# A change to a kernel

A Trainium2 kernel in raw Bass. Each change is traced through the code before it is run; then its result is given, and at the end why.

## The inputs

From the reference program:

~~~python
D_MODEL = 1024
BATCH = 1
SEQ = 256
DEPTH = 2
DEC_BATCH = 1
DEC_SEQ = 32
PAST_LEN = 512
CHUNK = 64
MIX_WIDTH = D_MODEL
C_CONV = MIX_WIDTH // 2
CONV_WIDTH = 31
N_HEADS = 8
HEAD_DIM = (MIX_WIDTH - C_CONV) // N_HEADS
ATT_WIDTH = N_HEADS * HEAD_DIM
N_IDX_HEADS = 8
IDX_DIM = 64
MAX_TOPK = 256
Q_BLOCK = 128
D_FF = 2816
ROPE_THETA = 10000.0
EPS = 1e-6
ATT_SCALE = HEAD_DIM ** -0.5
IDX_SCALE = IDX_DIM ** -0.5
IDX_HEAD_SCALE = N_IDX_HEADS ** -0.5
IN_COLS = 2 * C_CONV + 3 * ATT_WIDTH + N_IDX_HEADS * IDX_DIM + IDX_DIM + N_IDX_HEADS
kernel_name = 'hymba_conformer_dsa_stream_step'
_drawn_inputs = setup_inputs
def setup_inputs(seed: int = 0) -> dict:
    key = jax.random.key(seed)
    ks = jax.random.split(key, 24)
    f32 = jnp.float32
    def nrm(k, shape, scale):
        return jax.random.normal(k, shape, f32) * scale
    def gain(k, shape):
        return 1.0 + 0.02 * jax.random.normal(k, shape, f32)
    return {
        'x_prompt': nrm(ks[0], (BATCH, SEQ, D_MODEL), 1.0),
        'x_sample': nrm(ks[1], (DEC_BATCH, DEC_SEQ, D_MODEL), 1.0),
        'cache_k': nrm(ks[2], (DEPTH, DEC_BATCH, PAST_LEN, N_HEADS, HEAD_DIM), 1.0),
        'cache_v': nrm(ks[3], (DEPTH, DEC_BATCH, PAST_LEN, N_HEADS, HEAD_DIM), 1.0),
        'cache_kidx': nrm(ks[4], (DEPTH, DEC_BATCH, PAST_LEN, IDX_DIM), 1.0),
        'state_conv': nrm(ks[5], (DEPTH, DEC_BATCH, CONV_WIDTH - 1, C_CONV), 0.5),
        'ffn1_norm_pre': gain(ks[6], (DEPTH, D_MODEL)),
        'ffn1_norm_post': gain(ks[7], (DEPTH, D_MODEL)),
        'ffn1_w_up': nrm(ks[8], (DEPTH, D_MODEL, 2 * D_FF), D_MODEL ** -0.5),
        'ffn1_w_down': nrm(ks[9], (DEPTH, D_FF, D_MODEL), D_FF ** -0.5),
        'mix_norm_pre': gain(ks[10], (DEPTH, D_MODEL)),
        'mix_norm_post': gain(ks[11], (DEPTH, D_MODEL)),
        'w_in': nrm(ks[12], (DEPTH, D_MODEL, IN_COLS), D_MODEL ** -0.5),
        'conv_w': nrm(ks[13], (DEPTH, CONV_WIDTH, C_CONV), CONV_WIDTH ** -0.5),
        'conv_b': nrm(ks[14], (DEPTH, C_CONV), 0.02),
        'conv_ln_g': gain(ks[15], (DEPTH, C_CONV)),
        'conv_ln_b': nrm(ks[16], (DEPTH, C_CONV), 0.02),
        'w_out': nrm(ks[17], (DEPTH, MIX_WIDTH, D_MODEL), MIX_WIDTH ** -0.5),
        'ffn2_norm_pre': gain(ks[18], (DEPTH, D_MODEL)),
        'ffn2_norm_post': gain(ks[19], (DEPTH, D_MODEL)),
        'ffn2_w_up': nrm(ks[20], (DEPTH, D_MODEL, 2 * D_FF), D_MODEL ** -0.5),
        'ffn2_w_down': nrm(ks[21], (DEPTH, D_FF, D_MODEL), D_FF ** -0.5),
    }
def setup_inputs(seed=0):
    import zlib
    import numpy as np
    out = dict(_drawn_inputs(seed))
    spreads = {}
    factors = {'ffn2_norm_pre': 3.009, 'ffn2_norm_post': 3.907}
    for name, (base, spread) in spreads.items():
        noise = np.random.default_rng([zlib.crc32(name.encode()), seed]).standard_normal(out[name].shape)
        drawn = base * np.exp(spread * noise) if base else spread * noise
        out[name] = __import__('jax').numpy.asarray(drawn.astype(out[name].dtype))
    for name, factor in factors.items():
        out[name] = (out[name] * factor).astype(out[name].dtype)
    return out
~~~

## The kernel

This version passes the check below. Parts that the changes do not touch are left out, as marked.

~~~python
from contextlib import ExitStack
import numpy as np
import concourse.bass as bass
from concourse import mybir
F32 = mybir.dt.float32
F32R = mybir.dt.float32r
ALU = mybir.AluOpType
ACT = mybir.ActivationFunctionType
P = 128
D = 1024
SEQ = 256
DEC = 32
T = SEQ + DEC
# ... lines 14 to 23 left out
HEADS = 8
HD = 64
# ... lines 26 to 36 left out
TOK = [(0, 128), (128, 128), (256, 32)]
# ... lines 38 to 46 left out
WIDX = HD + HEADS
# ... lines 48 to 52 left out
QUAD = P // 4
# ... lines 54 to 59 left out
PROJ_BANK = (0, 0, 0, 4, 0, 4)
INDEX_BANKS = (2, 3, 7, 6)
PARTS = (8, 8, 6)
QI, A, G, Q, K, V = 0, 4, 8, 12, 16, 20
# ... lines 64 to 71 left out
def build(nc, ins, consts, outs):
    (y_prompt, y_sample, prompt_k, prompt_v, prompt_ki, prompt_conv,
     sample_k, sample_v, sample_ki, sample_conv) = outs
    with ExitStack() as ctx:
# ... lines 76 to 78 left out
        at = [0]
        def sb(name, shape, dt=F32):
            size = int(np.prod(shape[1:])) * 4
            t = nc.alloc_sbuf_tensor_at(name, list(shape), dt, offset=BASE + at[0])
            at[0] += (size + 31) // 32 * 32
            assert at[0] <= SIZE - 64, (name, at[0])
            return t
        def sem(name):
            return ctx.enter_context(nc.semaphore(name))
        raw = sb("raw", [P, 2, 8, STRIP])
        whi = sb("whi", [P, 4, 8, P], F32R)
        wlo = sb("wlo", [P, 4, 8, P], F32R)
        x = sb("x", [P, KD, T])
        hh = sb("hh", [P, KD, T], F32R)
        hl = sb("hl", [P, KD, T], F32R)
# ... lines 94 to 99 stand in the diff
        root = sb("root", [P, T])
        rinv = sb("rinv", [P, T])
# ... lines 102 to 107 stand in the diff
        ghi = sb("ghi", [P, KF * T], F32R)
        glo = sb("glo", [P, KF * T], F32R)
        g_end = at[0]
        proj_at = at[0]
        proj = sb("proj", [P, 24 * T])
        ident = sb("ident", [P, P])
        ones = sb("ones", [P, P])
        swap = sb("swap", [P, P])
        cosT = sb("cosT", [P, T])
        sinT = sb("sinT", [P, T])
# ... lines 118 to 121 left out
        wiT = sb("wiT", [WIDX, T])
        wrow = sb("wrow", [P, 3 * HEADS])
        rcol = sb("rcol", [P, 3])
        rtok = sb("rtok", [P, 3])
        wS = sb("wS", [P, 2])
        wdiag = sb("wdiag", [P, 2, DEC])
        stack = sb("stack", [P, DEC])
# ... lines 129 to 136 left out
        at[0] = g_at
# ... lines 138 to 142 left out
        ropa = sb("ropa", [P, 3, T])
        ropb = sb("ropb", [P, 3, T])
        kc_at = at[0]
        kc = sb("kc", [P, 4, CC])
        at[0] = kc_at
# ... lines 148 to 153 left out
        at[0] = g_at
        sqx = sb("sqx", [P, KD, T])
        at[0] = rel_at
        prob = sb("prob", [P, 2, SKEYS])
        at[0] = ropa_at
# ... lines 159 to 161 left out
        at[0] = g_at
        pairT = sb("pairT", [P, 4, 384])
        assert at[0] <= rel_at
        at[0] = proj_at
# ... lines 166 to 168 left out
        at[0] = proj_at + QI * T * 4
        rep.append(sb("rep1", [P, 4, 2, SPAN]))
        assert at[0] <= proj_at + Q * T * 4
        at[0] = proj_at + Q * T * 4
        kidx = sb("kidx", [P, 4, 2 * HD])
        wtail = sb("wtail", [P, KD, WIDX])
        assert at[0] <= proj_at + K * T * 4
        at[0] = proj_at + K * T * 4
# ... lines 177 to 179 left out
        assert at[0] <= proj_at + V * T * 4
        at[0] = proj_at + V * T * 4
        wthi = sb("wthi", [P, KD, WIDX], F32R)
        wtlo = sb("wtlo", [P, KD, WIDX], F32R)
        assert at[0] <= proj_at + 24 * T * 4
# ... lines 185 to 190 stand in the diff
        at[0] = g_at
        xrow = sb("xrow", [P, 3, D])
        fill = sb("fill", [P, 512], F32R)
        gain0 = sb("gain0", [KD, P])
        par0 = sb("par0", [P, KD])
        sqx0 = sb("sqx0", [P, KD, T])
        assert at[0] <= g_end
        ps = ctx.enter_context(nc.psum_tensor("ps", [P, 8 * 512], F32))
        def bank(b, rows=slice(0, P), lo=0, n=T):
            return ps[rows, 512 * b + lo:512 * b + lo + n]
# ... lines 201 to 214 left out
        hi_ready = sem("hi_ready")
        lo_ready = sem("lo_ready")
# ... lines 217 to 223 left out
        root_ready = sem("root_ready")
        r_ready = sem("r_ready")
# ... lines 226 to 239 left out
        proj_saved = sem("proj_saved")
# ... lines 241 to 250 left out
        rope_mm = sem("rope_mm")
        rope_prod = sem("rope_prod")
        rope_done = sem("rope_done")
        rope_turned = sem("rope_turned")
        maskS_ready = sem("maskS_ready")
# ... lines 256 to 261 stand in the diff
        kiTs_ready = sem("kiTs_ready")
        lgS_done = sem("lgS_done")
        scoreS_saved = sem("scoreS_saved")
        lg_done = sem("lg_done")
# ... lines 266 to 322 left out
        def _(sp):
            def load(q, wait, src, n=8):
                sp.wait_ge(lo_ready, wait)
                sp.dma_start(raw[:, q, 0:n, :], src).then_inc(loaded[q], 16)
# ... lines 327 to 342 left out
            def replicate(b):
                for j in range(4):
                    for g in range(4):
                        sp.dma_start(rep[b][QUAD * j:QUAD * (j + 1), g, :, :],
                                     ext[QUAD * g:QUAD * (g + 1), 2 * b:2 * b + 2, j:j + SPAN]).then_inc(rep_in[b], 16)
# ... lines 348 to 435 left out
        def _(act):
            n_chain = [0]
            def link(ins_):
                n_chain[0] += 1
                ins_.then_inc(act_chain, 1)
                act.wait_ge(act_chain, n_chain[0])
# ... lines 442 to 461 left out
            def post_root(s, half_step):
                k = 4.0 if half_step else 1.0
                act.wait_ge(ss_done, s + 1)
                act.activation(rcol[:], ps[:].rearrange("p (b n) -> p b n", b=8)[:, 5:8, 0], ACT.Sqrt,
                               bias=epsc[:, 1:2] if half_step else epsc[:, 0:1], scale=k / D).then_inc(root_ready, 1)
            def save_y(s, c, b, slot, unit, scale=1.0):
# ... lines 468 to 470 left out
                act.activation(y[:, bass.ds(c * T, T)], bank(b), ACT.Copy, scale=scale).then_inc(y_saved, 1)
            def sqrt_table():
                link(act.activation(stat[:, 80:81], epsc[:, 0:1], ACT.Sqrt))
            def ffn(f, s):
                u = ffn_unit(f)
                def up_step(i, first):
# ... lines 477 to 486 left out
                    for j in range(2):
                        split_quad(u + 4, i, 2 + j)
                        act.wait_ge(gt_ready, KF * f + 2 * i + j + 1)
                        act.activation(ghi[:, bass.ds((2 * i + j) * T, T)], gt[:, j * T:(j + 1) * T],
                                       ACT.Copy).then_inc(ghi_ready, 1)
# ... lines 492 to 494 left out
                if f == 0:
                    act.wait_ge(par_T, 2)
                    act.activation(par[:], bank(4, n=120), ACT.Copy).then_inc(par_ready, 1)
                    act.wait_ge(taps_T, 1)
                    act.activation(tap4[:], bank(5, n=DEPTH * GROUPS * TQ), ACT.Copy).then_inc(par_ready, 1)
                sqrt_table()
                ud = u + U_UP
                def last_hi_part(unit, half):
# ... lines 503 to 506 left out
                    act.activation(whi[:, 3, k, :], raw[:, 1, k, P:2 * P],
                                   ACT.Copy).then_inc(hi_ready if half else last_hi, 1)
# ... lines 509 to 518 left out
                def save_x(n):
                    half, tt = divmod(n, 3)
                    act.wait_ge(xT_done, n + 1)
                    act.activation(xout[:, tt, half * 512:(half + 1) * 512], bank(OUT_BANK_X[n], n=512),
                                   ACT.Copy).then_inc(xrow_ready, 1)
# ... lines 524 to 536 left out
                if f % 2 == 0:
                    act.wait_ge(tail_in, 16 * (f // 2 + 1))
                    act.activation(wthi[:], wtail[:], ACT.Copy).then_inc(tail_hi, 1)
# ... lines 540 to 543 left out
            def save_rows(m, c):
                if c in (1, 2):
                    tt = c - 1
                    act.wait_ge(krow_T, 3 * m + tt + 1)
                    act.activation(krow[:, tt, :], bank(tt, n=CC), ACT.Copy).then_inc(krow_ready, 1)
                if c == 3:
                    act.wait_ge(krow_T, 3 * m + 3)
                    act.activation(krow[0:DEC, 2, :], bank(2, slice(64, 64 + DEC), n=CC), ACT.Copy).then_inc(krow_ready, 1)
                if c in (4, 5):
                    g = c - 4
                    act.wait_ge(crow_T, 2 * m + g + 1)
                    act.activation(crow[:, g, :], bank(2, slice(32 * g, 32 * g + HIST), n=CC), ACT.Copy).then_inc(crow_ready, 1)
            def save_cached(m, c):
                if c != 3:
                    return
                act.wait_ge(kidx_T, m + 1)
                act.activation(kiTs[:, 0:PAST], bank(7, n=PAST), ACT.Copy).then_inc(kiTs_ready, 1)
            def mixer(m, s):
# ... lines 562 to 568 stand in the diff
                if m:
# ... lines 570 to 593 stand in the diff
                act.wait_ge(st_T, m + 1)
                act.activation(ext[:, :, HIST + SEQ:HIST + SEQ + HIST],
                               bank(4, n=CT * HIST).rearrange("p (c t) -> p c t", c=CT), ACT.Copy).then_inc(st_ready, 1)
                for n, hp in enumerate((1, 2, 3, 0)):
                    act.wait_ge(kcT_done, 4 * m + n + 1)
                    act.activation(kTs[:, hp, 0:PAST], bank(4 + hp, n=PAST), ACT.Copy).then_inc(kTs_ready, 1)
# ... lines 600 to 602 left out
                split_next(G)
# ... lines 604 to 612 left out
                def turn_halves(k):
                    s = (5 + k) % 3
                    act.wait_ge(rope_prod, 2 * (13 * m + 5 + k) + 1)
                    act.wait_ge(rope_done, 13 * m + max(5, 3 + k))
                    for j in range(4):
                        last = act.activation(ropa[QUAD * j:QUAD * (j + 1), s, :],
                                              ropb[QUAD * (j ^ 1):QUAD * ((j ^ 1) + 1), s, :], ACT.Copy,
                                              scale=1.0 if j % 2 else -1.0)
# ... lines 621 to 635 left out
                def save_sample_keys(hp):
                    act.wait_ge(rope_done, 13 * m + 9 + hp + 1)
                    act.activation(kTs[:, hp, PAST:SKEYS], proj[:, (K + hp) * T + SEQ:(K + hp + 1) * T],
                                   ACT.Copy).then_inc(kTs_ready, 1)
# ... lines 640 to 664 left out
                def save_pT(n):
                    act.wait_ge(pT_done, 10 * m + n + 1)
                    if n < 2:
                        act.activation(probT[:, n, 0:512], bank(0, n=512), ACT.Copy)
                        act.activation(probT[0:DEC, n, 512:640], bank(1, slice(0, DEC), n=P),
                                       ACT.Copy).then_inc(pT_ready, 1)
                    else:
                        if n >= 6:
                            act.wait_ge(pv_done, 10 * m + 3 * (n // 2) - 6)
                        act.activation(pairT[:, n % 4, :], bank(0, n=384), ACT.Copy).then_inc(pT_ready, 1)
                def scale_sample(n):
                    act.wait_ge(pv_done, 10 * m + (1, 4)[n])
                    act.wait_ge(p_ready, 10 * m + n + 1)
                    act.activation(attS[:, n, :], bank(3, lo=HD * n, n=HD), ACT.Copy,
                                   scale=stat[:, 8 * n + 6:8 * n + 7]).then_inc(attS_ready, 1)
                def save_att_sample():
                    act.wait_ge(attS_T, m + 1)
                    act.activation(y[:, 4 * T:8 * T].rearrange("p (c t) -> p c t", c=4)[:, :, SEQ:T],
                                   bank(3, lo=P, n=P).rearrange("p (c t) -> p c t", c=4), ACT.Copy).then_inc(att_saved, 1)
                def save_att(hp):
                    act.wait_ge(pv_done, 10 * m + (3, 6, 8, 10)[hp])
                    act.activation(y[:, (4 + hp) * T:(4 + hp) * T + SEQ], bank(2 + hp % 2, n=SEQ),
                                   ACT.Copy).then_inc(att_saved, 1)
# ... lines 688 to 739 left out
                for ct in range(CT):
                    act.wait_ge(cn_ready, 4 * m + ct + 1)
                    link(act.activation(y[:, ct * T:(ct + 1) * T], y[:, ct * T:(ct + 1) * T], ACT.Silu,
                                        bias=par[:, cvec(2, m, ct):cvec(2, m, ct) + 1],
                                        scale=par[:, cvec(1, m, ct):cvec(1, m, ct) + 1]))
# ... lines 745 to 789 left out
        def _(dve):
            n_chain = [0]
            def link(ins_):
                n_chain[0] += 1
                ins_.then_inc(dve_chain, 1)
                dve.wait_ge(dve_chain, n_chain[0])
            def split_lo(unit, raw_slot, split_slot, half, n=8):
                dve.wait_ge(hi_ready, unit + 1)
                cols = slice(half * P, (half + 1) * P)
                dve.tensor_tensor(wlo[:, split_slot, 0:n, :], raw[:, raw_slot, 0:n, cols],
                                  whi[:, split_slot, 0:n, :].bitcast(F32), ALU.subtract).then_inc(lo_ready, 1)
# ... lines 801 to 831 left out
            def residual(s, g, hq_next, g_next, last=None):
                if s == 0:
                    dve.wait_ge(par_ready, 3)
                dve.wait_ge(root_ready, 2 * s + 2)
# ... lines 836 to 841 left out
                dve.tensor_scalar(old, x[:, 0, :], par[:, g_next:g_next + 1], None, ALU.mult).then_inc(dve_chain, 1)
# ... lines 843 to 847 left out
                def gained(c):
                    if c >= 2:
                        dve.wait_ge(x_ready, 8 * (s + 1) + c - 1)
                    dve.scalar_tensor_tensor(out=upd[:, (c % 2) * T:(c % 2 + 1) * T], in0=y[:, c * T:(c + 1) * T],
                                             scalar=par[:, g + c:g + c + 1], in1=bank(6, lo=8),
                                             op0=ALU.mult, op1=ALU.mult).then_inc(dve_chain, 1)
                    n_chain[0] += 1
                    chain[c] = n_chain[0]
                def add(c):
                    dve.wait_ge(dve_chain, chain[c])
                    dve.tensor_tensor(x[:, c, :], x[:, c, :], upd[:, (c % 2) * T:(c % 2 + 1) * T],
                                      ALU.add).then_inc(x_ready, 1)
                gained(0)
                dve.wait_ge(dve_chain, max(chain[0], old_ready))
                dve.scalar_tensor_tensor(out=hh[:, 0, :], in0=upd[:, 0:T], scalar=par[:, g_next:g_next + 1], in1=old,
                                         op0=ALU.mult, op1=ALU.add).then_inc(hh_ready, 1)
# ... lines 864 to 875 left out
            def ffn(f, s, g, hq_next, g_next):
                u = ffn_unit(f)
                def up_step(i, first):
# ... lines 879 to 884 left out
                    for j in range(2):
                        dve.wait_ge(w_used, u + 4 * i + j + 1)
                        dve.tensor_tensor(sil[:, j * T:(j + 1) * T], bank(b0[j]), rinv[:], ALU.mult).then_inc(gr_ready, 1)
# ... lines 888 to 894 left out
                    for j in range(2):
# ... lines 896 to 898 left out
                        dve.tensor_tensor(gt[:, j * T:(j + 1) * T], bank(b0[2 + j]), rinv[:],
                                          ALU.mult).then_inc(up_ready, 1)
                        dve.wait_ge(up_ready, KF * f + 2 * i + j + 1)
                        dve.wait_ge(silu_ready, KF * f + 2 * i + j + 1)
                        dve.tensor_tensor(gt[:, j * T:(j + 1) * T], gt[:, j * T:(j + 1) * T],
                                          sil[:, j * T:(j + 1) * T], ALU.mult).then_inc(gt_ready, 1)
# ... lines 905 to 911 left out
                def down_step(i, last):
                    for d in range(2):
                        for j in range(6):
# ... lines 915 to 919 left out
                            if jj < 12 or i == 0 or not (last or jj == 15):
                                split_lo(ud + 12 * i + jj, r % 2, jj % 4, half, PARTS[r % 3] if jj < 12 else 8)
# ... lines 922 to 925 left out
                down_step(1, f == 2 * DEPTH - 1)
                last = None
                if f < 2 * DEPTH - 1:
                    last = (ffn_unit(f + 1) if f % 2 else mix_unit(f // 2), f + 1)
# ... lines 930 to 948 stand in the diff
                    dve.wait_ge(rope_done, 13 * m + 3 + k)
                    dve.tensor_tensor(ropb[:, (5 + k) % 3, :], bank(b), sinR[:], ALU.mult).then_inc(rope_prod, 1)
                    dve.tensor_tensor(bank(b), bank(b), cosR[:], ALU.mult).then_inc(rope_prod, 1)
                def qk_total(k):
                    b = PROJ_BANK[(Q + k) // 4] + k % 4
                    dve.wait_ge(rope_prod, 2 * (13 * m + 6 + k))
                    dve.wait_ge(rope_turned, 8 * m + k + 1)
                    dve.tensor_tensor(proj[:, (Q + k) * T:(Q + k + 1) * T], bank(b), ropa[:, (5 + k) % 3, :],
                                      ALU.add).then_inc(rope_done, 1)
                def glu_gate(k):
                    dve.wait_ge(w_used, u + G + k + 1)
                    dve.tensor_tensor(bank(k), bank(k), rinv[:], ALU.mult).then_inc(glu_r, 1)
                def glu_close(k):
                    dve.wait_ge(sig_ready, 4 * m + k + 1)
                    link(dve.tensor_tensor(bank(k), bank(k), rinv[:], ALU.mult))
                    dve.wait_ge(proj_saved, 8 * m + k + 1)
                    a = proj[:, (A + k) * T:(A + k + 1) * T]
                    dve.tensor_tensor(ext[:, k, HIST:HIST + SEQ], bank(k, n=SEQ), a[:, 0:SEQ], ALU.mult)
                    dve.tensor_tensor(ext[:, k, EXT - DEC:EXT], bank(k, lo=SEQ, n=DEC), a[:, SEQ:T],
                                      ALU.mult).then_inc(u_ready, 1)
                mine = {}
                def top_round(r):
# ... lines 971 to 973 left out
                    for pick in range(2):
                        for rows, a, b, o in lists:
                            if o in mine:
                                dve.wait_ge(dve_chain, mine[o])
                            if pick == 0:
                                ins_ = dve.max(m8[rows, o:o + 8], score[rows, a:b])
                            else:
                                ins_ = dve.match_replace(score[rows, a:b], m8[rows, o:o + 8], score[rows, a:b], TAKEN)
                            ins_.then_inc(dve_chain, 1)
                            n_chain[0] += 1
                            mine[o] = n_chain[0]
                if m == 0:
                    dve.wait_ge(const_in, 16 * 4)
                else:
# ... lines 988 to 1018 stand in the diff
                        dve.wait_ge(rel_used, 8 * m + h)
                    for a, b, w0 in ((0, P, 0), (P, 384, 8)):
                        src = bank(INDEX_BANKS[h % 4], lo=a, n=b - a)
                        w = wrow[:, w0 + h:w0 + h + 1]
                        if h == 0:
                            last = dve.tensor_scalar(score[:, a:b], src, w, None, ALU.mult)
                        else:
                            last = dve.scalar_tensor_tensor(out=score[:, a:b], in0=src, scalar=w,
                                                            in1=score[:, a:b], op0=ALU.mult, op1=ALU.add)
# ... lines 1028 to 1055 left out
                dve.tensor_scalar(maskS[0:DEC, :], score[0:DEC, 384:928], TAKEN, NEG,
                                  ALU.not_equal, ALU.mult).then_inc(maskS_ready, 1)
# ... lines 1058 to 1060 left out
                def softmax_max(n):
# ... lines 1062 to 1074 left out
                    dve.tensor_scalar(stat[:, c + 2:c + 2 + k], stat[:, c:c + k], -1.0, None,
                                      ALU.mult).then_inc(max_ready, 1)
# ... lines 1077 to 1104 left out
                for tt, (t0, n) in enumerate(TOK):
                    dve.wait_ge(vrow_T, 3 * m + tt + 1)
                    dve.tensor_scalar(vrow[0:n, tt, :], bank(1 + tt, slice(0, n), n=CC), rtok[0:n, tt:tt + 1], None,
                                      ALU.mult).then_inc(vrow_ready, 1)
# ... lines 1109 to 1150 left out
                for ct in range(CT):
                    yc = y[:, ct * T:(ct + 1) * T]
                    dve.tensor_tensor(yc, yc, cinv[:], ALU.mult).then_inc(cn_ready, 1)
# ... lines 1154 to 1174 left out
            def head_hl(c):
                dve.wait_ge(hh_ready, c + 1)
                dve.wait_ge(x_ready, c + 1)
                dve.scalar_tensor_tensor(out=hl[:, c, :], in0=x[:, c, :], scalar=par0[:, c:c + 1],
                                         in1=hh[:, c, :].bitcast(F32), op0=ALU.mult, op1=ALU.subtract).then_inc(hl_ready, 1)
# ... lines 1180 to 1204 left out
            for n in range(6):
                half, tt = divmod(n, 3)
# ... lines 1207 to 1209 left out
                dve.scalar_tensor_tensor(out=piece, in0=bank(OUT_BANK_Y[n], n=512), scalar=rcol[:, tt:tt + 1],
                                         in1=piece, op0=ALU.mult, op1=ALU.add).then_inc(yrow_ready, 1)
        @block.gpsimd
        def _(pool):
            def split_lo(unit, raw_slot, split_slot, half):
                pool.wait_ge(hi_ready, unit + 1)
                cols = slice(half * P, (half + 1) * P)
                pool.tensor_tensor(wlo[:, split_slot, :, :], raw[:, raw_slot, :, cols],
                                   whi[:, split_slot, :, :].bitcast(F32), ALU.subtract).then_inc(lo_ready, 1)
            def step(u0, i):
                for rel in range(4):
                    split_lo(u0 + 4 * i + rel, rel // 2, rel, rel % 2)
            pool.memset(taprow[:], 0.0).then_inc(taprow_zero, 1)
            pool.wait_ge(taprow_zero, 1)
            pool.wait_ge(lo_ready, 4)
            for l in range(DEPTH):
                for q in range(TQ):
                    n = min(4, TAPS - 4 * q)
                    pool.dma_start(taprow[q:P:TQ, l, 0:n * QUAD].rearrange("g (j c) -> g j c", c=QUAD),
                                   ins["conv_w"][l, 4 * q:4 * q + n, :].rearrange("j (g c) -> g j c",
                                                                                  c=QUAD)).then_inc(taps_in, 16)
            for name, dst in (("swap", swap), ("cosT", cosT), ("sinT", sinT), ("stack", stack)):
                pool.dma_start(dst[:], consts[name]).then_inc(const_in, 16)
            def conv_weights(m, ct):
# ... lines 1234 to 1236 left out
                eye = stack[:].rearrange("p (o c) -> p o c", o=1).to_broadcast([P, 4 * TQ, QUAD])
                tap = tap4[:, n:n + 4 * TQ].rearrange("p (n o) -> p n o", o=1).to_broadcast([P, 4 * TQ, QUAD])
                pool.tensor_tensor(wconv[:, ct % 2, :, :], eye, tap, ALU.mult).then_inc(wconv_ready, 1)
            for m in range(DEPTH):
                u = mix_unit(m)
                if m == 0:
                    pool.wait_ge(par_ready, 3)
                    pool.wait_ge(const_in, 16 * 4)
# ... lines 1245 to 1251 stand in the diff
                pool.tensor_tensor(cosR[:], cosT[:], rinv[:], ALU.mult).then_inc(cos_ready, 1)
                pool.tensor_tensor(sinR[:], sinT[:], rinv[:], ALU.mult).then_inc(cos_ready, 1)
                with pool.Fori(1, 6) as i:
                    step(u + 4, i)
# ... lines 1256 to 1258 left out
        def _(pe):
            def triple(out, slot, k, hi, lo, start, stop):
# ... lines 1261 to 1263 left out
            def sum_squares(s):
                pe.wait_ge(accx_ready, s + 1)
                pe.matmul(bank(6), ones[:], accx[:], start=True, stop=True).then_inc(sx_done, 1)
# ... lines 1267 to 1315 left out
            def first_step(u0, hq, banks, order=range(KD), s=None, m=None, halves=None, merged=MERGED):
                if halves is None:
                    pe.wait_ge(lo_ready, u0 + 4)
                else:
                    pe.wait_ge(lo_ready, u0 + 3)
# ... lines 1321 to 1323 left out
                for n, k in enumerate(order[:merged]):
                    if halves is not None and n == 4:
                        pe.wait_ge(lo_ready, u0 + 4)
# ... lines 1327 to 1333 left out
                    if m is not None:
                        tail(k)
                if m is not None:
# ... lines 1337 to 1339 left out
                    last.then_inc(tail_done, 1)
                for rel in range(4):
                    for n, k in enumerate(order[merged:], merged):
                        if rel == 0:
# ... lines 1344 to 1350 stand in the diff
                for rel in range(4):
                    if second and f % 2 and rel < 3:
                        if rel < 2:
                            pe.wait_ge(krow_ready, 3 * (f // 2) + rel + 1)
                        else:
                            pe.wait_ge(crow_ready, 2 * (f // 2) + 2)
                    pe.wait_ge(lo_ready, u + 4 * i + rel + 1)
# ... lines 1358 to 1362 left out
            def turn_x(n):
                half, tt = divmod(n, 3)
# ... lines 1365 to 1372 left out
            def down_step(f, s, i, first):
                ud = ffn_unit(f) + U_UP
                for d in range(2):
                    for part in range(3):
                        for col in range(2):
                            j = 6 * d + 2 * part + col
                            pe.wait_ge(lo_ready, ud + 12 * i + j + 1)
# ... lines 1380 to 1405 left out
            def head_step():
# ... lines 1407 to 1410 left out
                def first_parts(rel):
# ... lines 1412 to 1417 left out
                    pe.wait_ge(lo_ready, rel + 1)
# ... lines 1419 to 1433 left out
                for rel in range(2, 4):
                    pe.wait_ge(lo_ready, rel + 1)
# ... lines 1436 to 1439 left out
            def ffn(f, s, hq):
# ... lines 1441 to 1447 left out
                if f == 0:
                    pe.wait_ge(par_in, 16 * 9)
                    pe.transpose(bank(4, n=120), prow[:], ident[0:120, 0:120]).then_inc(par_T, 1)
# ... lines 1451 to 1457 left out
            def mixer(m, s, hq):
                u = mix_unit(m)
                def in_part(j, b, ks):
                    for k in ks:
                        last = triple(bank(b), j % 4, k, hh[:, k, :], hl[:, k, :], k == 0, k == KD - 1)
                    if ks[-1] == KD - 1:
                        last.then_inc(w_used, 1)
# ... lines 1465 to 1473 stand in the diff
                        pe.wait_ge(rel_used, 8 * m + h0 - 2)
                    for lo, n, keys in ((0, P, P), (P, SEQ, SEQ)):
                        for h in heads:
                            r = slice((h % 2) * HD, (h % 2 + 1) * HD)
                            q0 = (QI + h // 2) * T + lo
                            last = pe.matmul(bank(INDEX_BANKS[h % 4], lo=lo, n=n), proj[r, q0:q0 + P], kiT[r, 0:keys],
                                             start=True, stop=True)
                            if lo:
                                last.then_inc(lg_done, 1)
                def sample_logits():
# ... lines 1484 to 1489 stand in the diff
                            o = slice(32 * j, 32 * j + 32)
                            q = proj[r, (QI + h // 2) * T + SEQ:(QI + h // 2 + 1) * T]
                            pe.matmul(bank(b, o, n=PAST), q, kiTs[r, 0:PAST], start=True, stop=True)
                            last = pe.matmul(bank(b + 1, o, n=DEC), q, kiTs[r, PAST:SKEYS], start=True, stop=True)
                        last.then_inc(lgS_done, 1)
                def sample_scores():
                    pe.wait_ge(wrow_ready, m + 1)
                    for g in range(2):
                        for j in range(4):
                            last = pe.matmul(bank(4, slice(DEC * j, DEC * (j + 1)), n=STRIP_S), wdiag[:, g, :],
                                             relS[:, g, STRIP_S * j:STRIP_S * (j + 1)], start=(g == 0), stop=(g == 1))
                    last.then_inc(scoreS_done, 1)
                first_step(u, hq, (0, 1, 2, 3), s=s, m=m, halves=2 * m + 1)
                pe.wait_ge(rope_prod, 2 * (13 * m + 1))
                for half in range(2):
                    o = bank(5, slice(half * HD, (half + 1) * HD))
# ... lines 1506 to 1535 stand in the diff
                in_unit(A + 2, 2)
                pe.wait_ge(rel_used, 8 * m + 6)
                in_unit(A + 3, 3)
                pe.wait_ge(scoreS_saved, m + 1)
                pe.wait_ge(rel_used, 8 * m + 8)
                pe.wait_ge(state_in, 16 * (m + 1))
                for ct in range(CT):
                    last = pe.transpose(bank(4, lo=HIST * ct, n=HIST), statein[:, ct * P:(ct + 1) * P],
                                        ident[0:HIST, 0:HIST])
# ... lines 1545 to 1552 left out
                for k in range(4):
                    pe.wait_ge(proj_saved, 8 * m + k + 1)
# ... lines 1555 to 1563 left out
                pe.wait_ge(rope_done, 13 * m + 6)
                in_unit(V, 4)
                pe.wait_ge(rope_done, 13 * m + 7)
                in_unit(V + 1, 5)
                def conv(ct, half):
                    b = 5 + 2 * (ct % 2)
                    if half == 0:
                        pe.wait_ge(rep_in[ct // 2], 256 * (m + 1))
                        pe.wait_ge(wconv_ready, 4 * m + ct + 1)
                        if ct < 2:
                            pe.wait_ge(proj_saved, 8 * m + 6 + 2 * ct)
# ... lines 1575 to 1583 left out
                def conv_mean():
# ... lines 1585 to 1588 left out
                    pe.matmul(bank(5), ones[:], accx[:], start=False, stop=True).then_inc(mu_done, 1)
                def conv_var():
# ... lines 1591 to 1593 left out
                    pe.matmul(bank(7), ones[:], accx[:], start=False, stop=True).then_inc(csq_used, 1)
# ... lines 1595 to 1603 left out
                def logits_pair(n):
                    if n == 2:
                        pe.wait_ge(proj_saved, 8 * m + 7)
# ... lines 1607 to 1742 left out
            for n in range(6):
                half, tt = divmod(n, 3)
# ... lines 1745 to 1760 left out
def shape_constants():
# ... lines 1762 to 1766 left out
    swap = np.zeros((P, P), f)
# ... lines 1768 to 1772 left out
    return {"ident": np.eye(P, dtype=f), "swap": swap, "stack": np.tile(np.eye(DEC, dtype=f), (4, 1)),
# ... lines 1774 to 1791 left out
~~~

## The check

Each version is built for the chip and then run in the instruction-level simulator with its race detector on. The run must end, and the outputs must be finite and agree with the reference within bounds. A version can fail by a data race, a semaphore race, a deadlock, NaN or inf, wrong values, a read of memory that it has not written, or a refusal by the build. The simulator fills memory that was never written with NaN and refuses most reads of bytes that still belong to an earlier tile. The race detector takes semaphore waits and drains, with what follows from them, as order. Queue order serves between TensorE's matmuls and transposes, except in the row-tile case below; on another engine it does not order a compute instruction's write after an earlier compute instruction's read, whatever the distance. It also counts as data races, when nothing orders them, two engines on one PSUM bank and 32-partition quadrant, reads included; two matmuls from different row tiles of one tiling mode into one bank and quadrant; and two Pool instructions in which different Q7 cores both read or both write the same 16 partitions, the cores being counted from each operand's start partition. A wait on an engine's compute instruction covers its earlier compute instructions. Most reads of SBUF or PSUM bytes last written under another tensor's name are refused, padding included.

## Change 1, to the kernel above

~~~diff
--- before.py
+++ after.py
@@ -94,6 +94,7 @@
         y = sb("y", [P, KD * T])
         cinv = sb("cinv", [P, T])
         accx = sb("accx", [P, T])
+        sq_at = at[0]
         sq = sb("sq", [P, 2, T])
         ysq = sb("ysq", [P, 2 * T])
         acc = sb("acc", [P, T])
@@ -102,6 +103,7 @@
         shared_a = at[0]
         upd = sb("upd", [P, 2 * T])
         tail_at = at[0]
+        sil_at = at[0]
         sil = sb("sil", [P, 2 * T])
         gt = sb("gt", [P, 2 * T])
         g_at = at[0]
@@ -185,6 +187,11 @@
         at[0] = proj_at + G * T * 4
         xout = sb("xout", [P, 3, D])
         assert at[0] <= proj_at + 24 * T * 4
+        at[0] = sq_at
+        sinQI = sb("sinQI", [P, 4, T])
+        at[0] = sil_at
+        turnQI = sb("turnQI", [P, 4, T])
+        assert at[0] <= g_at
         at[0] = shared_a
         probT = sb("probT", [P, 2, 640])
         assert at[0] <= g_at
@@ -256,6 +263,10 @@
         maskS_copied = sem("maskS_copied")
         wi_T = sem("wi_T")
         wrow_ready = sem("wrow_ready")
+        wtok_ready = sem("wtok_ready")
+        wS_ready = sem("wS_ready")
+        index_turned = sem("index_turned")
+        last_turned = sem("last_turned")
         relS_ready = sem("relS_ready")
         scoreS_done = sem("scoreS_done")
         kidx_T = sem("kidx_T")
@@ -562,7 +573,7 @@
                 u = mix_unit(m)
                 def save_proj(k, n):
                     act.wait_ge(w_used, u + k + 1)
-                    act.activation(proj[:, k * T:(k + 1) * T], bank(PROJ_BANK[k // 4] + k % 4),
+                    act.activation(proj[:, k * T:(k + 1) * T], bank(7 if k == A else PROJ_BANK[k // 4] + k % 4),
                                    ACT.Copy).then_inc(proj_saved, 1)
                 def split_next(k):
                     split_quad(u + 4, k // 4, k % 4)
@@ -570,24 +581,38 @@
                     act.wait_ge(late_out, 16 * 4 * m)
                 act.wait_ge(tail_done, m + 1)
                 act.activation(wiT[HD:WIDX, :], bank(4, slice(HD, WIDX)), ACT.Copy).then_inc(tail_saved, 1)
+                def turn_index(k):
+                    act.wait_ge(rope_prod, 2 * (13 * m + 1 + k) + 1)
+                    for j in range(4):
+                        last = act.activation(turnQI[QUAD * j:QUAD * (j + 1), k, :],
+                                              sinQI[QUAD * (j ^ 1):QUAD * ((j ^ 1) + 1), k, :], ACT.Copy,
+                                              scale=1.0 if j % 2 else -1.0)
+                    last.then_inc(index_turned, 1)
                 split_next(QI)
-                split_next(QI + 1)
                 pre_root(s)
-                split_next(QI + 2)
-                split_next(QI + 3)
+                for k in range(3):
+                    turn_index(k)
                 act.wait_ge(rope_done, 13 * m + 1)
                 act.activation(kiTs[:, PAST:SKEYS], kiT[:, SEQ:T], ACT.Copy).then_inc(kiTs_ready, 1)
+                split_next(QI + 1)
                 save_proj(A, 0)
-                split_next(A)
+                split_next(QI + 2)
                 for g in range(2):
                     act.wait_ge(lgS_done, 2 * m + g + 1)
                     act.activation(relS[:, g, :], bank(4 + 2 * g, n=SKEYS), ACT.Relu,
                                    scale=(HD * HEADS) ** -0.5).then_inc(relS_ready, 1)
+                act.wait_ge(wS_ready, m + 1)
+                for g in range(2):
+                    last = act.activation(wdiag[:, g, :], stack[:], ACT.Copy, scale=wS[:, g:g + 1])
+                last.then_inc(wrow_ready, 1)
                 for h in range(HEADS):
+                    if h == 4:
+                        split_next(QI + 3)
                     b = INDEX_BANKS[h % 4]
                     act.wait_ge(lg_done, 8 * m + h + 1)
                     act.activation(bank(b, n=384), bank(b, n=384), ACT.Relu,
                                    scale=(HD * HEADS) ** -0.5).then_inc(rel_ready, 1)
+                split_next(A)
                 for k in range(A + 1, A + 4):
                     save_proj(k, k - A)
                     split_next(k)
@@ -930,19 +955,22 @@
                 residual(s, g, hq_next, g_next, last)
             def mixer(m, s, g, hq_next, g_next):
                 u = mix_unit(m)
-                def rope_products(k, src, cos, sin, rows=slice(0, P)):
-                    if k >= 3:
-                        dve.wait_ge(rope_done, 13 * m + k - 2)
-                    dve.tensor_tensor(ropa[rows, k % 3, :], src, cos[rows, :], ALU.mult).then_inc(rope_prod, 1)
-                    dve.tensor_tensor(ropb[rows, k % 3, :], src, sin[rows, :], ALU.mult).then_inc(rope_prod, 1)
-                def rope_total(k, tile, b):
-                    dve.wait_ge(rope_mm, 5 * m + k + 1)
-                    dve.tensor_tensor(tile, ropa[:, k % 3, :], bank(b), ALU.add).then_inc(rope_done, 1)
+                def key_products():
+                    rows = slice(0, HD)
+                    dve.tensor_tensor(ropa[rows, 0, :], bank(4, rows), cosT[rows, :], ALU.mult).then_inc(rope_prod, 1)
+                    dve.tensor_tensor(ropb[rows, 0, :], bank(4, rows), sinT[rows, :], ALU.mult).then_inc(rope_prod, 1)
                 def index_products(k):
                     dve.wait_ge(w_used, u + QI + k + 1)
-                    rope_products(1 + k, bank(k), cosT, sinT)
+                    dve.tensor_tensor(sinQI[:, k, :], bank(k), sinT[:], ALU.mult).then_inc(rope_prod, 1)
+                    dve.tensor_tensor(bank(k), bank(k), cosT[:], ALU.mult).then_inc(rope_prod, 1)
                 def index_total(k):
-                    rope_total(1 + k, proj[:, (QI + k) * T:(QI + k + 1) * T], (6, 7, 5, 6)[k])
+                    dve.wait_ge(rope_prod, 2 * (13 * m + 2 + k))
+                    if k < 3:
+                        dve.wait_ge(index_turned, 3 * m + k + 1)
+                    else:
+                        dve.wait_ge(last_turned, 4 * m + 4)
+                    dve.tensor_tensor(proj[:, (QI + k) * T:(QI + k + 1) * T], bank(k), turnQI[:, k, :],
+                                      ALU.add).then_inc(rope_done, 1)
                 def qk_products(k):
                     dve.wait_ge(w_used, u + Q + k + 1)
                     b = PROJ_BANK[(Q + k) // 4] + k % 4
@@ -988,31 +1016,30 @@
                     dve.wait_ge(late_out, 16 * 4 * m)
                 add_squares(s)
                 dve.wait_ge(tail_done, m + 1)
-                rope_products(0, bank(4, slice(0, HD)), cosT, sinT, slice(0, HD))
+                key_products()
                 index_products(0)
                 index_products(1)
                 rms_x(s)
-                dve.wait_ge(rope_mm, 5 * m + 1)
+                index_products(2)
+                index_products(3)
+                dve.wait_ge(rope_mm, m + 1)
                 dve.tensor_tensor(kiT[:], bank(5), rinv[:], ALU.mult).then_inc(rope_done, 1)
                 index_total(0)
-                index_products(2)
                 index_total(1)
-                index_products(3)
+                dve.wait_ge(wi_T, m + 1)
+                dve.tensor_copy(rtok[:, 0:2], bank(4, lo=24, n=2))
+                link(dve.tensor_copy(rtok[0:DEC, 2:3], bank(4, slice(0, DEC), 26, 1)))
+                for tt, (t0, n) in enumerate(TOK):
+                    last = dve.tensor_scalar(wrow[0:n, 8 * tt:8 * tt + 8], bank(4, slice(0, n), 8 * tt, 8),
+                                             rtok[0:n, tt:tt + 1], rtok[0:n, tt:tt + 1], ALU.mult, ALU.mult)
+                last.then_inc(wtok_ready, 1)
+                dve.wait_ge(wtok_ready, m + 1)
                 index_total(2)
                 index_total(3)
-                dve.wait_ge(wi_T, m + 1)
-                dve.tensor_copy(rtok[:, 0:2], bank(1, lo=24, n=2))
-                link(dve.tensor_copy(rtok[0:DEC, 2:3], bank(1, slice(0, DEC), 26, 1)))
-                for tt, (t0, n) in enumerate(TOK):
-                    last = dve.tensor_scalar(wrow[0:n, 8 * tt:8 * tt + 8], bank(1, slice(0, n), 8 * tt, 8),
-                                             rtok[0:n, tt:tt + 1], rtok[0:n, tt:tt + 1], ALU.mult, ALU.mult)
-                link(last)
                 for h in range(HEADS):
                     last = dve.tensor_copy(wS[32 * (h % 4):32 * (h % 4) + 32, h // 4:h // 4 + 1],
                                            wrow[0:DEC, 16 + h:17 + h])
-                link(last)
-                dve.tensor_scalar(wdiag[:, 0, :], stack[:], wS[:, 0:1], None, ALU.mult)
-                dve.tensor_scalar(wdiag[:, 1, :], stack[:], wS[:, 1:2], None, ALU.mult).then_inc(wrow_ready, 1)
+                last.then_inc(wS_ready, 1)
                 for h in range(HEADS):
                     dve.wait_ge(rel_ready, 8 * m + h + 1)
                     if h:
@@ -1245,7 +1272,18 @@
                 conv_weights(m, 0)
                 conv_weights(m, 1)
                 pool.wait_ge(lo_ready, u + 4)
-                step(u + 4, 0)
+                split_lo(u + 4, 0, 0, 0)
+                pool.wait_ge(rope_prod, 2 * (13 * m + 4) + 1)
+                pool.wait_ge(lo_ready, u + 5)
+                for j in range(4):
+                    if j:
+                        pool.wait_ge(last_turned, 4 * m + j)
+                    pool.tensor_scalar(turnQI[QUAD * j:QUAD * (j + 1), 3, :],
+                                       sinQI[QUAD * (j ^ 1):QUAD * ((j ^ 1) + 1), 3, :],
+                                       1.0 if j % 2 else -1.0, None, ALU.mult).then_inc(last_turned, 1)
+                pool.wait_ge(last_turned, 4 * m + 4)
+                for rel in range(1, 4):
+                    split_lo(u + 4 + rel, rel // 2, rel, rel % 2)
                 pool.wait_ge(r_ready, 3 * m + 2)
                 if m:
                     pool.wait_ge(rope_done, 13 * m)
@@ -1344,7 +1382,7 @@
                             pe.wait_ge(hl_ready, 8 * hq + n + 1)
                         last = triple(bank(banks[rel]), rel, k, hh[:, k, :], hl[:, k, :], False, n == KD - 1)
                     last.then_inc(w_used, 1)
-                    if rel == (3 if m is None else 2) and s is not None:
+                    if rel == (3 if m is None else 1) and s is not None:
                         sum_squares(s)
             def up_step(f, i, second=False):
                 u = ffn_unit(f)
@@ -1465,9 +1503,6 @@
                 def in_unit(j, b):
                     pe.wait_ge(lo_ready, u + j + 1)
                     in_part(j, b, range(KD))
-                def partner(k, b):
-                    pe.wait_ge(rope_prod, 2 * (13 * m + k + 1))
-                    pe.matmul(bank(b), swap[:], ropb[:, k % 3, :], start=True, stop=True).then_inc(rope_mm, 1)
                 def index_logits(h0):
                     heads = (h0, h0 + 1)
                     if h0 >= 4:
@@ -1484,6 +1519,8 @@
                     pe.wait_ge(kiTs_ready, 2 * m + 2)
                     for g in range(2):
                         b = 4 + 2 * g
+                        if g:
+                            pe.wait_ge(proj_saved, 8 * m + 1)
                         for j in range(4):
                             h = 4 * g + j
                             r = slice((h % 2) * HD, (h % 2 + 1) * HD)
@@ -1506,30 +1543,25 @@
                     pe.matmul(o, ident[0:HD, 0:HD], ropa[0:HD, 0, :], start=True, stop=False)
                     last = pe.matmul(o, swap[0:HD, 0:HD], ropb[0:HD, 0, :], start=False, stop=True)
                 last.then_inc(rope_mm, 1)
-                pe.wait_ge(root_ready, 2 * s + 1)
-                partner(1, 6)
-                partner(2, 7)
-                in_unit(A, 0)
-                pe.wait_ge(rope_done, 13 * m + 1)
-                partner(3, 5)
-                pe.wait_ge(rope_done, 13 * m + 2)
-                partner(4, 6)
                 pe.wait_ge(tail_saved, m + 1)
+                pe.wait_ge(r_ready, s + 1)
                 for tt, (t0, n) in enumerate(TOK):
-                    pe.transpose(bank(1, slice(0, n), 8 * tt, 8), wiT[HD:WIDX, t0:t0 + n], ident[HD:WIDX, HD:WIDX])
-                    last = pe.matmul(bank(1, slice(0, n), 24 + tt, 1), rinv[HD:HD + 1, t0:t0 + n], ones[HD:HD + 1, 0:1],
+                    pe.transpose(bank(4, slice(0, n), 8 * tt, 8), wiT[HD:WIDX, t0:t0 + n], ident[HD:WIDX, HD:WIDX])
+                    last = pe.matmul(bank(4, slice(0, n), 24 + tt, 1), rinv[HD:HD + 1, t0:t0 + n], ones[HD:HD + 1, 0:1],
                                      start=True, stop=True)
                 last.then_inc(wi_T, 1)
+                pe.wait_ge(kiTs_ready, 2 * m + 1)
+                in_unit(A, 7)
                 pe.wait_ge(rope_done, 13 * m + 5)
+                pe.wait_ge(wtok_ready, m + 1)
                 sample_logits()
                 index_logits(0)
                 pe.wait_ge(relS_ready, 2 * m + 2)
                 index_logits(2)
                 pe.wait_ge(lo_ready, u + A + 2)
-                pe.wait_ge(wrow_ready, m + 1)
                 in_part(A + 1, 1, range(0, 4))
+                index_logits(4)
                 sample_scores()
-                index_logits(4)
                 index_logits(6)
                 in_part(A + 1, 1, range(4, KD))
                 pe.wait_ge(rel_used, 8 * m + 5)
~~~

### Trace

1. Hunks in order.
- Two address marks, `sq_at` and `sil_at`.
- `sinQI` is laid over `sq`+`ysq`, `turnQI` over `sil`+`gt`.
- Four semaphores: `wtok_ready`, `wS_ready`, `index_turned`, `last_turned`.
- ACT `save_proj` reads A from bank 7.
- ACT gets `turn_index`, a new order of `split_next`, and the `wdiag` writes.
- DVE gets `key_products`, in-place index products in banks 0-3, totals from `turnQI`, and w tokens in bank 4.
- Pool turns index tile 3 between split 0 and splits 1-3.
- PE runs `sum_squares` at rel 1 and drops `partner`; `sample_logits` waits `proj_saved`.
- PE puts the wi transposes in bank 4, A in bank 7, and `sample_scores` after `index_logits(4)`.

2. Space. `sq` is 2·288·4 = 2304 bytes and `ysq` 2304; `sinQI` is 4608, so it ends exactly where `acc` begins. `sil`+`gt` is 4608 and `turnQI` is 4608, so `assert at[0] <= g_at` holds with equality. `tail_at` equals `sil_at`; a hidden tensor may be placed there, and no printed line shows it. `probT` covers 5120 bytes from `shared_a`, into `turnQI` slots 0 and 1, but is written only after the attention logits.

3. Earlier owners of these bytes. `gt` and `sil` were last read in the FFN. DVE passes `residual`, which waits `root_ready` 2s+2, before any index product; ACT and Pool start their turns on `rope_prod` from DVE. The down products and post norm lie between, so the old reads are ordered. The body of `add_squares` is left out. If it read `sq`, `index_products(0)` would need a wait behind it. The x squares have their own tensor `sqx` at `g_at`, so `sq` is probably not read there; the body remains unseen.

4. `rope_prod` count for m=0: key 1,2; tile 0 3,4; tile 1 5,6; tile 2 7,8; tile 3 9,10. `turn_index(k)` waits 2(1+k)+1 = 3, 5, 7, each the sin product. Pool waits 2·4+1 = 9. `index_total(k)` waits 4, 6, 8, 10. For m=1 everything shifts by 26. `rope_done`: kiT 1, totals 2..5, qk 6..13, as before. `rope_mm` is now one per mixer, and DVE waits m+1. `index_turned` gives 3 per mixer against `3 * m + k + 1`; `last_turned` gives 4 against `4 * m + 4`.

5. Is the in-place cos product a race with the sin product's read of the same bank? Both are on DVE with no wait, and the check says queue order does not order a write after a read there. The second instruction also reads the bank over the same elements in the same order. The printed `qk_products` has exactly this pair (`ropb` from `bank(b)`, then `bank(b)` in place) and passed this detector. That is evidence about the detector's treatment, not a rule, so some doubt remains. The total's read of the written bank is waited by `rope_prod`.

6. Values. The turn takes quadrant j from j^1 with sign -1 for even j, +1 for odd. `turn_halves` does the same for q and k, whose heads also have width 64. The index query stays without `rinv`; `rtok` is still applied twice.

7. Pool. Do different Q7 cores meet on one 16-partition block? Turn j writes partitions 32j.. with cores counted from there, while `split_lo` covers 128. `pool.wait_ge(lo_ready, u + 5)` orders split 0 and the earlier conv weights. `pool.wait_ge(last_turned, 4 * m + j)` separates the four turns, and the wait for 4m+4 precedes split 1. The GPSIMD page of the Trainium skill asks for exactly such waits, because consecutive Pool instructions are no barrier between cores. Operands are SBUF only, so none of them is in PSUM, which Pool cannot access. Value u+5 of `lo_ready` can only come from Pool's own split, since u+4 was already awaited.

8. Bank 4. The tail's rows 0-63 are read by the key products (PE waits `rope_prod` 2), rows 64-71 by ACT (PE waits `tail_saved`). Then the wi transposes write it, with `rinv` ordered by `r_ready` s+1 = 3m+2, the same number Pool uses. DVE reads behind `wi_T`. `sample_logits` overwrites bank 4 after `wtok_ready`, whose increment sits on the last reader and covers the earlier ones.

9. Bank 7. The cached index keys are read from it by ACT, which raises `kiTs_ready` to 2m+1, and PE waits for that before `in_unit(A, 7)`. ACT's save waits `w_used` u+5 and raises `proj_saved` to 8m+1. `sample_logits` with g=1 writes banks 6 and 7 after `pe.wait_ge(proj_saved, 8 * m + 1)`. Bank 6 was read by `pre_root`, which precedes `r_ready`. Bank 5 was read for kiT, before `rope_done` 5.

10. Removed `wrow_ready` wait ahead of `in_part(A + 1, 1, ...)`. Bank 1 no longer holds wi tokens; its last reader is `index_total(1)`, before `rope_done` 13m+5. `index_logits(0)` writes banks 2 and 3, whose totals fall under the same wait. `index_logits(2)` writes 7 and 6 after `relS_ready` 2m+2.

11. `wdiag` on ACT. `wS` is written by DVE after waiting `wtok_ready`, and ACT waits `wS_ready` m+1. `stack` came by DMA, ordered through DVE's `const_in` wait. A Copy with a [P,1] scale is already used in `scale_sample`. PE waits `wrow_ready` in `sample_scores`, and bank 4's logits were released by `relS_ready`.

12. Deadlock walk.
- ACT: split u+4 needs `w_used` u+1; `pre_root` needs `sum_squares`, which needs `accx_ready`, which DVE gives before its tail wait.
- DVE: products 0 and 1, `rms_x`, products 2 and 3 on `w_used` u+3, u+4, then kiT on `rope_mm`. PE reaches key rope after `first_step` without needing `r_ready`.
- Pool: split 0, turn 3, then split 1 needs ACT's split QI+1, after `rope_done` 1, which does not depend on Pool.
- PE's A needs `lo_ready` u+5 only. A+1 needs u+6, which Pool reaches after the turn.
- Middle: `index_logits(4)` needs `rel_used` 2; DVE gets there from `rel_ready` 1, 2, which ACT gives before its h=4 split. `sample_scores` now follows; printed loop lines wait on nothing from it, and hidden lines 1028 on hold the rest.
- Last: split A (u+8) needs `w_used` u+5 and the raw slot freed by `lo_ready` u+6, both past. A+3's `lo_ready` u+8 follows the h=4 split.

13. `sum_squares` at rel 1 writes bank 6 after `accx_ready`, hence after the residual's reads on DVE.

14. Weighing: no printed line yields a fault. The riskiest new access is A's accumulation in bank 7 against the cached keys and sample logits, closed by `kiTs_ready` 2m+1 and `proj_saved` 8m+1. Residual doubt lies in hidden users of `sq` and `tail_at`, and would appear as a data race or as a refused read of bytes last written under another tensor's name. The forecast is a pass.

Verdict before the run: it passes the check (chance of passing: 77 in 100).

### Result

The version passed the check.

## Why change 1 passed

A near version failed with a data race:

~~~text
RaceCondition: Serialization hazard (Pool instruction with Q7 core 2 reading SBUF partitions 32-47 then Pool instruction with Q7 core 0 reading SBUF partitions 32-47): the earlier instruction is Pool instruction #29 and engine Pool is only synchronized with Pool instructions through #5 when the current instruction issues; two Q7 cores both reading, or both writing, the same 16 SBUF partitions at the same time can corrupt data and hang the Pool engine (seen on trn2 hardware). Make the Pool engine wait for the earlier instruction's completion before it issues the current one.
Earlier instruction:
[cut]
~~~

From that version to this one:

~~~diff
--- before.py
+++ after.py
@@ -969,5 +969,5 @@
                         dve.wait_ge(index_turned, 3 * m + k + 1)
                     else:
-                        dve.wait_ge(last_turned, m + 1)
+                        dve.wait_ge(last_turned, 4 * m + 4)
                     dve.tensor_tensor(proj[:, (QI + k) * T:(QI + k + 1) * T], bank(k), turnQI[:, k, :],
                                       ALU.add).then_inc(rope_done, 1)
@@ -1275,9 +1275,12 @@
                 split_lo(u + 4, 0, 0, 0)
                 pool.wait_ge(rope_prod, 2 * (13 * m + 4) + 1)
+                pool.wait_ge(lo_ready, u + 5)
                 for j in range(4):
-                    last = pool.tensor_scalar(turnQI[QUAD * j:QUAD * (j + 1), 3, :],
-                                              sinQI[QUAD * (j ^ 1):QUAD * ((j ^ 1) + 1), 3, :],
-                                              1.0 if j % 2 else -1.0, None, ALU.mult)
-                last.then_inc(last_turned, 1)
+                    if j:
+                        pool.wait_ge(last_turned, 4 * m + j)
+                    pool.tensor_scalar(turnQI[QUAD * j:QUAD * (j + 1), 3, :],
+                                       sinQI[QUAD * (j ^ 1):QUAD * ((j ^ 1) + 1), 3, :],
+                                       1.0 if j % 2 else -1.0, None, ALU.mult).then_inc(last_turned, 1)
+                pool.wait_ge(last_turned, 4 * m + 4)
                 for rel in range(1, 4):
                     split_lo(u + 4 + rel, rel // 2, rel, rel % 2)
~~~

The most fragile place is Pool's turn of index tile 3. `split_lo(u + 4, 0, 0, 0)` reads all 128 partitions from start 0, so core 2 serves 32-47. The first turn (j = 0) reads `sinQI[QUAD * (j ^ 1):...]`, which starts at partition 32, so core 0 serves 32-47.

The near version had only the `rope_prod` wait between them. That wait follows DVE, not Pool's own split. Its message reports exactly this pattern: core 2 reading 32-47, then core 0 reading 32-47, with Pool synchronized only through #5 while the earlier instruction is #29. The message names no code line; the pair is likely split 0 and turn 0.

`pool.wait_ge(lo_ready, u + 5)` now holds Pool until its split completes, and that covers the earlier conv-weight products. After the turns, `pool.wait_ge(last_turned, 4 * m + 4)` keeps split 1, again counted from start 0, away from turns whose operands start at 32, 64 or 96.

The waits between turns separate no such pair, since the four turns read four different quadrants and write four different quadrants.

The deciding rule comes from the stated check and the message: different Q7 cores may not both read, or both write, the same 16 partitions unordered, cores being counted from the operand's start partition. A version with the new waits partly removed was not run.

On a chip. No chip run of this version is shown, and a pass in the simulator leaves that open.

The trace in hindsight. The forecast was right. Step 7 decided it: it counted cores from the start of the partitions that each turn writes, and named `lo_ready` u+5 and the wait for 4m+4. It did not count the cores of the reads, which start at quadrant j^1 and are what the message reports.

Two details are false. Step 7 says "The GPSIMD page of the Trainium skill asks for exactly such waits". That page asks for a wait when a Pool instruction reads partitions that another core wrote; here the clash is two reads.

Step 2 says `probT` reaches "into `turnQI` slots 0 and 1". It reaches 5120 - 2304 = 2816 bytes in, which is two slots of 1152 and 512 bytes of slot 2.

The pass settles, for the checker, the in-place doubt of step 5 and the unseen users of `sq` and `tail_at` in steps 2 and 3. Step 3 on `add_squares` and parts of steps 9 and 12 (`pre_root`, raw slots) rested on left-out lines.

To carry over. When a Pool instruction on a partition slice is put between full-height Pool instructions, count the Q7 cores from each operand's start and look for a wait on Pool's own completion, or an explicit Pool drain, both before and after the slice work; a wait on another engine's semaphore does not supply it unless that engine had waited for Pool, directly or through other engines.
